# Two-layer modulated trunk: attention and pooling mixer, state-space mixer, squared-ReLU MLPs

A Trainium2 kernel in Tile, and a series of changes to it. Each change is traced through the code, then its result is given.

The kernel keeps 256 tokens of width 2048 in SBUF as two 128-row tiles and updates them through two mixers and two MLPs. In most of the large products each fp32 operand is split into a rounded `hi` part and a remainder `lo`, made by ScalarE and VectorE, and TensorE accumulates the products in five `accp` and three `misc` PSUM banks. Weights stream by DMA into the four-slot `raw` tag and are split into the four-slot `hi` and `lo` tags, while a `Feed` slips the modulation jobs (`ada_run`) between loads and fills the columns of `mod`. In the first MLP, `turn_out` transposes the normalised tokens into `h.xr`, and `up_wide` sweeps 16 k-tiles in two half rows each, with eight banks open. Semaphores follow from the recorded tile accesses; `issue_after` only shapes the order of issue.

## The inputs

The reference program's inputs, by name, type and shape:

~~~text
x: float32 [1, 256, 2048]
c: float32 [1, 2048]
ada_w: float32 [2, 2048, 12288]
ada_b: float32 [2, 12288]
norm_mix: float32 [2, 2048]
norm_ffn: float32 [2, 2048]
ffn_w1: float32 [2, 2048, 8192]
ffn_w2: float32 [2, 8192, 2048]
even_w_in: float32 [1, 2048, 5120]
pool_w: float32 [1, 4, 128, 128]
pool_scale: float32 [1, 512]
even_w_out: float32 [1, 1024, 2048]
ssm_w_in: float32 [1, 2048, 10304]
ssm_conv_w: float32 [1, 4, 6144]
ssm_conv_b: float32 [1, 6144]
ssm_dt_bias: float32 [1, 64]
ssm_a_log: float32 [1, 64]
ssm_d: float32 [1, 64]
ssm_norm: float32 [1, 4096]
ssm_w_out: float32 [1, 4096, 2048]
final_norm: float32 [2048]
~~~

## The kernel

This version passes the check below. Parts that the changes do not touch are left out, as marked.

~~~python
from contextlib import ExitStack, nullcontext
import concourse.bass as bass
import concourse.tile as tile
from concourse import mybir
from concourse.masks import make_identity
from concourse._compat import with_exitstack
F32 = mybir.dt.float32
F32R = mybir.dt.float32r
AF = mybir.ActivationFunctionType
ALU = mybir.AluOpType
PSUM = bass.MemoryType.PSUM
DRAM = bass.MemoryType.DRAM
P = 128
T = 256
D = 2048
KT = D // P
EPS = 1e-6
GROUPS = 8
WINDOWS = (2, 4, 8, 16)
ALIGN, ROOM = 256, 16
MOVING, PAIR, THREE = (0, 0), (16, 0), (16, 16)
C_NMIX, C_NFFN, C_FIN, C_ADAB = 0, 32, 64, 80
C_PSCALE = C_ADAB + 192
C_CW = C_PSCALE + 4
C_CB = C_CW + 192
C_SNORM = C_CB + 48
C_DTB = C_SNORM + 32
C_ALOG = C_DTB + 1
C_SKIP = C_ALOG + 64
C_ALL = C_SKIP + 64
@with_exitstack
def trunk(ctx, tc, xin, cb, fin, adaT, par, m0, m1, tri_in, icnt, pw_in,
          wvq, wu, wqk, wo, sdt, sx, sz_in, swo, w1, w1w, w2, out):
    nc = tc.nc
    V, S, G, PE, SP = nc.vector, nc.scalar, nc.gpsimd, nc.tensor, nc.sync
    const = ctx.enter_context(tc.tile_pool(name="const", bufs=1))
    wp = ctx.enter_context(tc.tile_pool(name="weights", bufs=4))
    tp = ctx.enter_context(tc.tile_pool(name="temps", bufs=2))
    sp = ctx.enter_context(tc.tile_pool(name="small", bufs=4))
    accp = ctx.enter_context(tc.tile_pool(name="accp", bufs=5, space=PSUM))
    misc = ctx.enter_context(tc.tile_pool(name="miscp", bufs=3, space=PSUM))
    dram = ctx.enter_context(tc.tile_pool(name="scratch", bufs=1, space=DRAM))
    ones = const.tile([P, P], F32, name="ones")
    V.memset(ones, 1.0)
    x = [const.tile([P, D], F32, name=f"x{c}") for c in range(2)]
    cond = const.tile([P, D], F32, name="cond", tag="cond")
# ... lines 47 to 50 left out
    prm = const.tile([P, C_ALL], F32, name="prm")
# ... lines 52 to 54 left out
    tri = const.tile([P, P], F32, name="tri")
    SP.dma_start(tri, tri_in)
    ident = const.tile([P, P], F32, name="ident")
    make_identity(nc, ident)
    mhalf = const.tile([P, 2], F32, name="mhalf")
    V.memset(mhalf, -0.5)
    def xb(b, c):
        return x[c][:, b * 512:(b + 1) * 512]
    def pcol(c, n=1):
        return prm[:, c:c + n]
    SH1, SC1, G1, SH2, SC2, G2 = range(6)
    acc_ada = [const.tile([P, 96], F32, name=f"ada{l}") for l in range(2)]
    mod = [[const.tile([P, KT], F32, name=f"mod{l}_{i}") for i in range(6)] for l in range(2)]
    def ada_tile(l, i, kt):
        raw = wp.tile([P, D], F32, name="raw")
        SP.dma_start(raw, adaT[l, i * KT + kt])
        V.scalar_tensor_tensor(raw, raw, 1.0, cond, op0=ALU.mult, op1=ALU.mult,
                               accum_out=acc_ada[l][:, i * KT + kt:i * KT + kt + 1])
    def ada_finish(l, i, k0, n):
        src = acc_ada[l][:, i * KT + k0:i * KT + k0 + n]
        bias = pcol(C_ADAB + l * 96 + i * KT + k0, n)
        dst = mod[l][i][:, k0:k0 + n]
        if i in (SC1, SC2):
            tmp = sp.tile([P, 4], F32, name="adatmp")
            V.scalar_tensor_tensor(tmp[:, 0:n], src, 1.0, bias, op0=ALU.add, op1=ALU.add)
            V.tensor_tensor(dst, tmp[:, 0:n], pcol((C_NMIX if i == SC1 else C_NFFN) + l * KT + k0, n), op=ALU.mult)
        else:
            V.tensor_tensor(dst, src, bias, op=ALU.add)
    def ada_jobs(l, kinds, n=4):
        jobs = []
        for k0 in range(0, KT, n):
            for kt in range(k0, k0 + n):
                for i in kinds:
                    jobs.append((l, i, kt, n if kt == k0 + n - 1 else 0))
        return jobs
    def ada_run(job):
        l, i, kt, n = job
        ada_tile(l, i, kt)
        if n:
            ada_finish(l, i, kt + 1 - n, n)
            if i in (G1, G2) and kt == KT - 1:
                gate_row(l, i)
    gate, rows = [None], {}
    def gate_row(l, i):
        ps = misc.tile([P, 512], F32, name="mp")
        PE.transpose(ps[0:KT, 0:P], mod[l][i], ident)
        row = tp.tile([P, P], F32, name="grow", tag="corr", bufs=1)
        S.activation(row[0:KT], ps[0:KT, 0:P], AF.Copy)
        dr = dram.tile([KT, P], F32, name=f"g_dr{l}{i}")
        S.dma_start(dr, row[0:KT])
        rows[l, i] = dr
    def load_gate(l, i, tile):
        gate[0] = tile
        SP.dma_start(tile, rows[l, i].partition_broadcast(P))
    def gb(b, g=None):
        g = gate[0][:, b * 4:(b + 1) * 4, :] if g is None else g
        return g.rearrange("p k f -> p (k f)")
    class Feed:
        def __init__(self, jobs, slots, wait=0):
            self.jobs, self.rate = list(jobs), len(jobs) / slots
            self.credit = -wait * self.rate
        def tick(self):
            self.credit += self.rate
            while self.jobs and self.credit >= 1.0 - 1e-9:
                self.credit -= 1.0
                ada_run(self.jobs.pop(0))
        def drain(self, cond=lambda job: True):
            while self.jobs and cond(self.jobs[0]):
                ada_run(self.jobs.pop(0))
    feed = [Feed([], 1)]
    def load(ap, nk, width, off=MOVING):
        raw = wp.tile([P, D], F32, name="raw")
        SP.dma_start(raw[:, 0:nk * width], ap)
        half = nk // 2
        parts = [split(wp, raw[:, s * half * width:(s + 1) * half * width], half, off) for s in range(2)]
        feed[0].tick()
        return parts
    def split(pool, src, rows, off=MOVING):
        n = src.shape[1]
        hi, lo = (pool.tile([P, D // 2 + ROOM], F32R, name=name, align_bytes=ALIGN)[:, o:o + n] for name, o in zip(("hi", "lo"), off))
        S.activation(hi, src, AF.Copy)
        V.tensor_tensor(lo, src, hi.bitcast(F32), op=ALU.subtract)
        return hi.rearrange("p (k w) -> p k w", k=rows), lo.rearrange("p (k w) -> p k w", k=rows), rows
    class Stream:
        def __init__(self, aps, width):
            self.aps, self.width, self.halves, self.raw = aps, width, [], None
        def half(self, i):
            while len(self.halves) <= i:
                n = len(self.halves)
                ap, nk = self.aps[n // 2]
                if n % 2 == 0:
                    self.raw = wp.tile([P, D], F32, name="raw")
                    SP.dma_start(self.raw[:, 0:nk * self.width], ap)
                size = nk // 2 * self.width
                self.halves.append(split(wp, self.raw[:, (n % 2) * size:(n % 2 + 1) * size], nk // 2, PAIR))
                if n % 2:
                    feed[0].tick()
            return self.halves[i]
    def load_row(ap, pool):
        raw = pool.tile([P, D // 2], F32, name="rawh")
        SP.dma_start(raw, ap)
        return split(wp, raw, 1, THREE)
    def mm(acc, hi, lo, r, first, last, one=False, skip=False):
        if one:
            PE.matmul(acc, hi, r[:, 0:T], start=first, stop=False, skip_group_check=skip)
            PE.matmul(acc, hi, r[:, T:2 * T], start=False, stop=False, skip_group_check=skip)
            PE.matmul(acc, lo, r[:, 0:T], start=False, stop=last, skip_group_check=skip)
        else:
            PE.matmul(acc, hi, r, start=first, stop=False)
            PE.matmul(acc[:, T:2 * T], lo, r[:, 0:T], start=False, stop=last)
    def mm_chunk(acc, hi, lo, r, c, first):
        def part(ap):
            return ap.rearrange("p (s c t) -> p s c t", s=2, c=2)[:, :, c, :]
        PE.matmul(part(acc), hi, part(r), start=first and c == 0, stop=False, skip_group_check=True)
        PE.matmul(acc[:, T + c * P:T + (c + 1) * P], lo, r[:, c * P:(c + 1) * P], start=False, stop=False, skip_group_check=True)
    def opening(h, stream, nt, extra=None):
        acc = [accp.tile([P, 512], F32, name="acc") for _ in range(nt)]
        def tiles(kt):
            hi, lo, n = stream.half(kt // 2)
            for t in range(nt):
                ts = slice(t * P, (t + 1) * P)
                yield acc[t], hi[:, kt % 2, ts], lo[:, kt % 2, ts], h(kt)
        for kt in range(8):
            if kt == 2:
                h.piece_of(1, 0)
            if kt == 6:
                h.piece_of(0, 1)
            for a, hi, lo, r in tiles(kt):
                mm_chunk(a, hi, lo, r, 0, kt == 0)
        if extra:
            extra = extra()
        for kt in range(8):
            if kt == 1:
                h.piece_of(1, 1)
            if kt in (2, 4, 6):
                stream.half(3 + kt // 2)
            if kt in (2, 6):
                h.piece(2 + kt // 4)
            for a, hi, lo, r in tiles(kt):
                mm_chunk(a, hi, lo, r, 1, False)
            if extra:
                extra(kt)
        for kt in range(8, KT):
            for a, hi, lo, r in tiles(kt):
                PE.matmul(a, hi, r, start=False, stop=False, skip_group_check=True)
                PE.matmul(a[:, T:2 * T], lo, r[:, 0:T], start=False, stop=(kt == KT - 1), skip_group_check=True)
            if extra:
                extra(kt)
        return acc
    def gemm_ws(aps, rhs, width):
        nt = width // P
        acc = [accp.tile([P, 512], F32, name="acc") for _ in range(nt)]
        kt = 0
        total = sum(n for _, n in aps)
        for ap, nk in aps:
            for hi, lo, n in load(ap, nk, width, PAIR):
                for t, j in [(t, j) for t in range(nt) for j in range(n)]:
                    k = kt + j
# ... lines 213 to 215 left out
        return acc
    def xs_step(acc, a, hi, lo, first, last, cs=(0, 1)):
        for c in cs:
            ah, al = a[:, c * P:(c + 1) * P], a[:, T + c * P:T + (c + 1) * P]
            PE.matmul(acc[c], ah, hi, start=first, stop=False)
            PE.matmul(acc[c], ah, lo, start=False, stop=False)
            PE.matmul(acc[c], al, hi, start=False, stop=last)
    def gemm_xs(aps, lhs, width, done=None, nx=None):
        acc = [accp.tile([P, 512], F32, name="acc") for _ in range(2)]
# ... lines 225 to 240 left out
        return acc
    def chunks(ap, n=4):
        return [(ap[c], n) for c in range(ap.shape[0])]
    def evac(ps, dst):
        S.activation(dst, ps[:, 0:T], AF.Copy)
        V.tensor_tensor(dst, ps[:, T:2 * T], dst, op=ALU.add)
    ssq = [None, None]
    def add_square(b, c):
        if ssq[0] is None:
            ssq[0] = sp.tile([P, 8], F32, name="ssq")
        sq = tp.tile([P, 512], F32, name="sq", tag="gt", bufs=3)
        S.activation(sq, xb(b, c), AF.Square, accum_out=ssq[0][:, b * 2 + c:b * 2 + c + 1])
    def rms_base(n=3):
        t = sp.tile([P, 2], F32, name="sst")
        V.tensor_tensor(t, ssq[0][:, 0:2], ssq[0][:, 2:4], op=ALU.add)
        if n == 3:
            V.tensor_tensor(t, t, ssq[0][:, 4:6], op=ALU.add)
        ssq[1] = sp.tile([P, 2], F32, name="ssb")
        V.tensor_scalar(ssq[1], t, 1.0 / D, EPS, op0=ALU.mult, op1=ALU.add)
    def rms(c, n=3):
        ms = sp.tile([P, 1], F32, name="ms")
        base = ssq[1][:, c:c + 1]
        if n == 2:
            V.scalar_tensor_tensor(ms, ssq[0][:, 4 + c:5 + c], 1.0 / D, base, op0=ALU.mult, op1=ALU.add)
            base = ms
        V.scalar_tensor_tensor(ms, ssq[0][:, 6 + c:7 + c], 1.0 / D, base, op0=ALU.mult, op1=ALU.add)
        if c:
            ssq[0] = None
        r = sp.tile([P, 1], F32, name="rc")
        G.tensor_tensor(r, ms, mhalf[:, 0:1], op=ALU.pow)
        return r
    class Hidden:
        def __init__(self, l, a, b, stream=None, pool=None, base=3):
            self.l, self.a, self.b, self.stream, self.base = l, a, b, stream, base
            self.r, self.h, self.ready = [None, None], [None] * 4, None
            self.xr = pool.tile([P, KT, T], F32, name="xr", bufs=1) if pool else None
        def start(self, c):
            self.r[c] = rms(c, self.base)
        def beside(self, k):
            if self.xr is not None:
                if k == 7:
                    self.turn_out(0, 0)
            elif k in (2, 4):
                self.stream.half(k // 2 - 1)
            elif k == 7:
                self.piece_of(0, 0)
                self.ready = self.scaled(1, 0, True)
        def tile(self, i):
            if self.h[i] is None:
                self.h[i] = const.tile([P, 4, 2 * T], F32R, name=f"h{i}", tag=f"h{i}", align_bytes=ALIGN)
            return self.h[i]
        def scaled(self, i, c, on_act):
            xr = tp.tile([P, 512], F32, name="xr", tag="gt", bufs=3)
            if on_act:
                S.activation(xr, xb(i, c), AF.Copy, scale=self.r[c])
            else:
                V.tensor_scalar(xr, xb(i, c), self.r[c], None, op0=ALU.mult)
            return xr
        def turned(self, i):
            xr = [self.scaled(i, c, c == 1) for c in range(2)]
            out = []
            for j in range(2):
                ps = misc.tile([P, 512], F32, name="mp")
                for k in range(2):
                    for c in range(2):
                        PE.transpose(ps[:, k * T + c * P:k * T + (c + 1) * P],
                                     xr[c][:, (j * 2 + k) * P:(j * 2 + k + 1) * P], ident)
                out.append(ps)
            return out
        def turned_of(self, i, c, on_act=True):
            xr, self.ready = self.ready or self.scaled(i, c, on_act), None
            ps = misc.tile([P, 512], F32, name="mp")
            for k in range(4):
                PE.transpose(ps[:, k * P:(k + 1) * P], xr[:, k * P:(k + 1) * P], ident)
            return ps
        def turn_out(self, i, c):
            ps = self.turned_of(i, c, i % 2 == 0)
            dst = self.xr[:, i * 4:(i + 1) * 4, c * P:(c + 1) * P]
            src = ps.rearrange("p (k t) -> p k t", k=4)
            if i % 2:
                S.activation(dst, src, AF.Copy)
            else:
                self.turned_last = V.tensor_copy(dst, src)
        def affine(self, kt):
            return mod[self.l][self.a][:, kt:kt + 1], mod[self.l][self.b][:, kt:kt + 1]
        def make(self, kt, t, hf=None):
            hf = hf or tp.tile([P, T], F32, name="hf", tag="hf")
            hv = self(kt)
            sc, bi = self.affine(kt)
            S.activation(hv[:, 0:T], t, AF.Identity, bias=bi, scale=sc)
            S.activation(hf, t, AF.Identity, bias=bi, scale=sc)
            V.tensor_tensor(hv[:, T:2 * T], hf, hv[:, 0:T].bitcast(F32), op=ALU.subtract)
            return hf
        def piece(self, i):
            for j, ps in enumerate(self.turned(i)):
                for k in range(2):
                    kt = i * 4 + j * 2 + k
                    self.modulate(kt, ps[:, k * T:(k + 1) * T], 0, T)
        def piece_of(self, i, c):
            ps = self.turned_of(i, c)
            for k in range(4):
                self.modulate(i * 4 + k, ps[:, k * P:(k + 1) * P], c * P, P)
        def modulate(self, kt, src, t0, n):
            hf = tp.tile([P, T], F32, name="hf", tag="hf")[:, 0:n]
            hv = self(kt)
            sc, bi = self.affine(kt)
            hi, lo = hv[:, t0:t0 + n], hv[:, T + t0:T + t0 + n]
            V.tensor_scalar(hf, src, sc, bi, op0=ALU.mult, op1=ALU.add)
            S.activation(hi, hf, AF.Copy)
            V.tensor_tensor(lo, hf, hi.bitcast(F32), op=ALU.subtract)
        def __call__(self, kt):
            return self.tile(kt // 4)[:, kt % 4, :]
    def gated(ps, b, c, g=None):
        t = tp.tile([P, 512], F32, name="gt", tag="gt", bufs=3)
        V.tensor_tensor(t, ps, gb(b, g), op=ALU.mult)
        return V.tensor_tensor(xb(b, c), xb(b, c), t, op=ALU.add)
    class Ending:
        def load(self):
            self.frow = const.tile([P, D], F32, name="cond", tag="cond")
            SP.dma_start(self.frow, fin.partition_broadcast(P))
        def weigh(self, b, c):
            V.tensor_tensor(xb(b, c), xb(b, c), self.frow[:, b * 512:(b + 1) * 512], op=ALU.mult)
        def beside(self, k):
            pass
        def start(self, c):
            r = rms(c)
            for b in (3, 0, 1, 2):
                o = self.out[c][:, b * 512:(b + 1) * 512]
                if b == 3:
                    V.scalar_tensor_tensor(o, xb(b, c), r, self.frow[:, b * 512:(b + 1) * 512], op0=ALU.mult, op1=ALU.mult)
                elif b == 2:
                    V.tensor_scalar(o, xb(b, c), r, None, op0=ALU.mult)
                else:
                    S.activation(o, xb(b, c), AF.Copy, scale=r)
                SP.dma_start(out[c, :, b * 512:(b + 1) * 512], o)
    def up_wide(h, jobs):
        for i in range(1, 4):
            h.turn_out(i, 0)
        for i in range(4):
            h.turn_out(i, 1)
        with tc.tile_pool(name="sweep1", bufs=4) as fp:
            acc = [accp.tile([P, 512], F32, name="acc") for _ in range(5)] + [misc.tile([P, 512], F32, name="mp") for _ in range(3)]
            for kt in range(KT):
                for half in range(2):
                    last = h.last_gate if 0 < 2 * kt + half < 4 else h.turned_last
                    if half == 0:
                        h.make(kt, h.xr[:, kt, :])
                    elif jobs:
                        with tc.issue_after(h.turned_last.ins):
                            ada_run(jobs.pop(0))
                    with tc.issue_after(last.ins) if kt + half else nullcontext():
                        hi, lo, _ = load_row(w1w[kt, :, half * 1024:(half + 1) * 1024], fp)
                    for j in range(8):
                        n = half * 8 + j
                        ts = slice(j * P, (j + 1) * P)
                        mm(acc[n // 2][:, (n % 2) * T:(n % 2 + 1) * T], hi[:, 0, ts], lo[:, 0, ts], h(kt),
                           kt == 0 and n % 2 == 0, kt == KT - 1, True, True)
        return acc
    def mlp(l, h, nx, wide=()):
        wacc = up_wide(h, list(wide)) if wide else None
        if wide:
            h.pools.close()
        with tc.tile_pool(name=f"mlp{l}", bufs=2) as mp:
            ym = [mp.tile([P, D], F32, name=f"ym{c}", bufs=1) for c in range(2)]
            hid = {}
            def new_hid(q, b):
                hid[q, b] = mp.tile([P, 4, 2 * T], F32R, name="hid", bufs=5, align_bytes=ALIGN)
                return hid[q, b]
            def new_z():
                return mp.tile([P, T], F32, name="z", bufs=3)
            def squared_relu(src, z, ht, t):
                hi, lo = ht[:, t, 0:T], ht[:, t, T:2 * T]
                S.activation(z, src, AF.Relu)
                S.activation(hi, z, AF.Square)
                S.activation(z, z, AF.Square)
                V.tensor_tensor(lo, z, hi.bitcast(F32), op=ALU.subtract)
            def up(q, b, first=False):
                acc = opening(h, h.stream, 4) if first else gemm_ws(chunks(w1[l, q * 4 + b]), h, 512)
                ht = new_hid(q, b)
                for t in range(4):
                    z = new_z()
                    evac(acc[t], z)
                    squared_relu(z, z, ht, t)
            def down(q, b):
                def done(acc, c):
                    gated(acc, b, c)
                    add_square(b, c)
                    if b == 3:
                        nx.start(c)
                    elif isinstance(nx, Ending):
                        nx.weigh(b, c)
                aps, lhs = chunks(w2[l, q, b]), lambda k: hid[q, k // 4][:, k % 4, :]
                if q == 3 and b == 3:
                    feed[0].drain()
                    rms_base()
                    gemm_xs(aps, lhs, 512, done, nx)
                    return
                acc = gemm_xs(aps, lhs, 512)
                for c in range(2):
# ... lines 440 to 442 left out
                    elif q < 3:
                        V.tensor_tensor(yv, acc[c], yv, op=ALU.add)
                        if q == 2:
                            V.tensor_tensor(yv, yv, gb(b), op=ALU.mult)
# ... lines 447 to 458 left out
            for q in range(4):
# ... lines 460 to 462 left out
                if q == 1:
                    feed[0].drain(lambda job: job[0] == l)
                    load_gate(l, G2, mp.tile([P, KT, P], F32, name="gate", bufs=1))
# ... lines 466 to 471 left out
    def mixer0(ctx0, jobs2, following):
        maskp = ctx0.enter_context(tc.tile_pool(name="maskp", bufs=1, side="right"))
        mask0 = maskp.tile([P, 384], F32, name="mask0")
        mask1 = maskp.tile([P, 768], F32, name="mask1")
        inv = maskp.tile([P, 4, 16], F32, name="inv")
        pw = maskp.tile([P, 4, P], F32, name="pw")
        with tc.tile_pool(name="sweep0", bufs=4) as fp:
# ... lines 479 to 484 left out
            vacc = [[(accp.tile([P, 512], F32, name="acc") if g * 2 + c < 5 else misc.tile([P, 512], F32, name="mp"))
                     for c in range(2)] for g in range(3)]
            qacc = [misc.tile([P, 512], F32, name="mp") for _ in range(2)]
            jobs = ada_jobs(0, (SC1, SH1), 1)
            full = {}
            def half_row(kt, half):
                raw = fp.tile([P, D // 2], F32, name="rawh")
# ... lines 492 to 521 left out
        with tc.tile_pool(name="mix0", bufs=2) as mp:
# ... lines 523 to 526 left out
            catp = ctx0.enter_context(tc.tile_pool(name="catp", bufs=1, side="right"))
            cat_a = catp.tile([P, 4, 2 * T], F32R, name="cat_a", align_bytes=ALIGN)
            cat_p = catp.tile([P, 4, 2 * T], F32R, name="cat_p", align_bytes=ALIGN)
            wins = [mp.tile([P, 16 + T], F32, name=f"win{i}", bufs=1) for i in range(4)]
# ... lines 531 to 533 left out
            for g in range(3):
                row = []
                for c in range(2):
                    v = mp.tile([P, 512], F32, name=f"v{g}{c}", bufs=1)
# ... lines 538 to 540 left out
            def head(pr, par, qk):
                hd = 2 * pr + par
                sl = slice(par * 64, par * 64 + 64)
                s0 = mp.tile([P, 384], F32, name="s0")
                s1 = mp.tile([P, 768], F32, name="s1")
                mx = mp.tile([P, 4], F32, name="mx")
                nb = mp.tile([P, 2], F32, name="nb")
                den = mp.tile([P, 2], F32, name="den")
                rden = mp.tile([P, 2], F32, name="rden")
                ps = misc.tile([P, 512], F32, name="mp")
                for g in range(3):
                    PE.matmul(ps[:, g * P:(g + 1) * P], qk[g][0][sl, 0:P], qk[g][1][sl, 0:P], start=True, stop=True)
                V.tensor_tensor_reduce(s0, ps[:, 0:384], mask0, scale=1.0, scalar=-3e38, op0=ALU.add, op1=ALU.max, accum_out=mx[:, 0:1])
                ps = misc.tile([P, 512], F32, name="mp")
                for g in range(2):
                    PE.matmul(ps[:, g * T:(g + 1) * T], qk[g][0][sl, P:T], qk[g][1][sl, :], start=True, stop=True)
                V.tensor_tensor_reduce(s1[:, 0:512], ps, mask1[:, 0:512], scale=1.0, scalar=-3e38, op0=ALU.add, op1=ALU.max, accum_out=mx[:, 1:2])
                ps = misc.tile([P, 512], F32, name="mp")
                PE.matmul(ps[:, 0:T], qk[2][0][sl, P:T], qk[2][1][sl, :], start=True, stop=True)
                V.tensor_tensor_reduce(s1[:, 512:768], ps[:, 0:T], mask1[:, 512:768], scale=1.0, scalar=-3e38, op0=ALU.add, op1=ALU.max, accum_out=mx[:, 2:3])
                V.tensor_scalar(nb[:, 0:1], mx[:, 0:1], -0.125, None, op0=ALU.mult)
                V.tensor_scalar(nb[:, 1:2], mx[:, 1:2], mx[:, 2:3], -0.125, op0=ALU.max, op1=ALU.mult)
# ... lines 563 to 567 left out
                pt = mp.tile([P, 9 * P], F32, name="pt")
# ... lines 569 to 574 left out
                for i0, i1 in ((0, 4), (4, 8), (8, 9)):
                    ps = misc.tile([P, 512], F32, name="mp")
# ... lines 577 to 580 left out
                o = misc.tile([P, 512], F32, name="mp")
                hs = slice(hd * 64, hd * 64 + 64)
                for g in range(3):
                    PE.matmul(o[sl, 0:T], vt[g][0][:, hs], pt[:, g * T:(g + 1) * T], start=(g == 0), stop=False)
                    PE.matmul(o[sl, P:T], vt[g][1][:, hs], pt[:, (6 + g) * P:(7 + g) * P], start=False, stop=(g == 2))
                S.activation(cat_a[sl, pr, 0:T], o[sl, 0:T], AF.Copy)
                V.tensor_tensor(cat_a[sl, pr, T:2 * T], o[sl, 0:T], cat_a[sl, pr, 0:T].bitcast(F32), op=ALU.subtract)
            feed[0] = Feed(jobs2, 29)
            tiles = []
            for b in range(6):
                if b:
                    acc = gemm_ws(chunks(wqk[b - 1]), h, 512)
                else:
                    acc = [qacc[t // 2][:, (t % 2) * T:(t % 2 + 1) * T] for t in range(4)]
                for t in range(4):
                    q = mp.tile([P, T], F32, name="qk", bufs=9)
                    if b:
                        evac(acc[t], q)
                    else:
                        S.activation(q, acc[t], AF.Copy)
                    tiles.append(q)
# ... lines 602 to 607 left out
            for gi in range(4):
# ... lines 609 to 611 left out
                for j in range(gi + 1):
                    n = wins[2 + j % 2]
                    V.tensor_tensor(n[:, 16:], s[:, 16:], s[:, 16 - (1 << j):16 + T - (1 << j)], op=ALU.add)
                    s = n
                d = mp.tile([P, T], F32, name="dif", bufs=1)
                V.scalar_tensor_tensor(d, s[:, 16:], 1.0 / WINDOWS[gi], u[:, 16:], op0=ALU.mult, op1=ALU.subtract)
                f = mp.tile([P, 16], F32, name="fix")
                V.tensor_tensor(f, s[:, 16:32], inv[:, gi, :], op=ALU.mult)
                V.tensor_tensor(d[:, 0:16], f, u[:, 16:32], op=ALU.subtract)
                ps = misc.tile([P, 512], F32, name="mp")
                PE.matmul(ps[:, 0:T], pw[:, gi, :], d, start=True, stop=True)
                scol = pcol(C_PSCALE + gi)
                S.activation(cat_p[:, gi, 0:T], ps[:, 0:T], AF.Copy, scale=scol)
                V.scalar_tensor_tensor(cat_p[:, gi, T:2 * T], ps[:, 0:T], scol, cat_p[:, gi, 0:T].bitcast(F32),
                                       op0=ALU.mult, op1=ALU.subtract)
        nx = following()
        for b0 in (0, 2):
            acc = [[accp.tile([P, 512], F32, name="acc") for _ in range(2)] for _ in range(2)]
            if b0 == 0:
                load_gate(0, G1, const.tile([P, KT, P], F32, name="gate", tag="h3", align_bytes=ALIGN))
            for i, cat in enumerate((cat_a, cat_p)):
                parts = []
                for b in (b0, b0 + 1):
                    parts.append(load(wo[b, i], 4, 512))
                if i and b0:
                    feed[0].drain()
                    rms_base(2)
                for cs in ((0,), (1,)) if i and b0 else ((0, 1),):
                    for b in (b0, b0 + 1):
                        for k in range(4):
                            if cs == (1,):
                                nx.beside((b - b0) * 4 + k)
                            hi, lo, n = parts[b - b0][k // 2]
                            xs_step(acc[b - b0], cat[:, k, :], hi[:, k % 2, :], lo[:, k % 2, :],
                                    i == 0 and k == 0, i == 1 and k == 3, cs)
                        if i:
                            for c in cs:
                                nx.last_gate = gated(acc[b - b0][c], b, c)
                                add_square(b, c)
                    if i and b0:
                        nx.start(cs[0])
        return nx
    pair = [0]
    def mixer1(h, nx):
        with tc.tile_pool(name="mix1", bufs=2) as mp:
            acc, first = dt_and_first(h, mp)
            H = 64
            def t64(name, tag, bufs):
                return mp.tile([P, T], F32, name=name, tag=tag, bufs=bufs)[0:H]
            v, s, s2, po = (t64(n, "bc", 4) for n in ("dt_v", "dt_s", "dt_s2", "dt_po"))
            av, e, aT = (t64(n, "xs", 5) for n in ("dt_av", "dt_e", "aT"))
            corr = tp.tile([P, T], F32, name="corr", bufs=1)
            S.activation(corr[0:H], acc[0:H, T:2 * T], AF.Copy)
            V.scalar_tensor_tensor(v, acc[0:H, 0:T], prm[0:H, C_DTB:C_DTB + 1], corr[0:H], op0=ALU.add, op1=ALU.add)
            S.activation(av, v, AF.Abs)
            S.activation(e, av, AF.Exp, scale=-1.0)
            V.tensor_scalar(s2, e, 2.0, None, op0=ALU.add)
            V.reciprocal(s, s2)
            V.tensor_tensor(s, s, e, op=ALU.mult)
            V.tensor_tensor(s2, s, s, op=ALU.mult)
            V.tensor_scalar(po, s2, 1.0 / 19.0, None, op0=ALU.mult)
            for n in (17, 15, 13, 11, 9, 7, 5, 3):
                V.scalar_tensor_tensor(po, po, 1.0 / n, s2, op0=ALU.add, op1=ALU.mult)
            V.scalar_tensor_tensor(po, po, 1.0, s, op0=ALU.add, op1=ALU.mult)
            S.activation(v, v, AF.Relu)
            V.scalar_tensor_tensor(v, po, 2.0, v, op0=ALU.mult, op1=ALU.add)
            ea = mp.tile([P, H], F32, name="ea", bufs=1)
            S.activation(ea, pcol(C_ALOG, H), AF.Exp)
            dtok, atok = [], []
            wend = mp.tile([P, H], F32, name="wend", bufs=1)
            expa = mp.tile([P, H], F32, name="expa", bufs=1)
            for c in range(2):
                ps = misc.tile([P, 512], F32, name="mp")
                PE.transpose(ps[:, 0:H], v[:, c * P:(c + 1) * P], ident[0:H, 0:H])
                dk = mp.tile([P, H], F32, name=f"dtok{c}", bufs=1)
                S.activation(dk, ps[:, 0:H], AF.Copy)
                da = mp.tile([P, H], F32, name="da", bufs=1)
                V.scalar_tensor_tensor(da, dk, -1.0, ea, op0=ALU.mult, op1=ALU.mult)
                ps = misc.tile([P, 512], F32, name="mp")
                PE.matmul(ps[:, 0:H], tri, da, start=True, stop=True)
                PE.matmul(ps[0:H, P:2 * P], da, tri, start=True, stop=True)
                if c == 0:
                    PE.matmul(ps[:, 2 * P:2 * P + H], ones, da, start=True, stop=True)
                ak = mp.tile([P, H], F32, name=f"atok{c}", bufs=1)
                S.activation(ak, ps[:, 0:H], AF.Copy)
# ... lines 697 to 705 left out
            a_dr = dram.tile([H, T], F32, name="a_dr")
            S.dma_start(a_dr, aT)
            def conv_silu(ps, ch, dst):
                xp = mp.tile([P, 3 + T], F32, name="xp")
                G.memset(xp[:, 0:3], 0.0)
                evac(ps, xp[:, 3:])
                cv = mp.tile([P, T], F32, name="cv")
                S.activation(cv, xp[:, 0:T], AF.Identity, bias=pcol(C_CB + ch), scale=pcol(C_CW + ch))
                for j in range(1, 4):
                    V.scalar_tensor_tensor(cv, xp[:, j:j + T], pcol(C_CW + j * 48 + ch), cv, op0=ALU.mult, op1=ALU.add)
                S.activation(dst, cv, AF.Silu)
            def b8(ap):
                return ap.unsqueeze(2).to_broadcast([P, 8, 64])
            def v8(ap):
                return ap.rearrange("p (h e) -> p h e", h=8)
            yn = {}
            def group(g):
                bt = mp.tile([P, T], F32, name="bc", tag="bc", bufs=4)
                ct = mp.tile([P, T], F32, name="bc", tag="bc", bufs=4)
                xs = [mp.tile([P, T], F32, name="xs", tag="xs", bufs=5) for _ in range(4)]
                hs = slice(g * 8, g * 8 + 8)
                em = []
                for c in range(2):
                    a = mp.tile([P, 8, P], F32, name="em", bufs=3)
# ... lines 730 to 738 left out
                ps = misc.tile([P, 512], F32, name="mp")
                for c in range(2):
                    PE.matmul(ps[:, c * P:(c + 1) * P], bt[:, c * P:(c + 1) * P], ct[:, c * P:(c + 1) * P], start=True, stop=True)
                cbm = mp.tile([P, 2, P], F32, name="cbm", bufs=1)
# ... lines 743 to 745 left out
                ps = misc.tile([P, 512], F32, name="mp")
                PE.transpose(ps[:, 0:P], bt[:, 0:P], ident)
                btok = mp.tile([P, P], F32, name="btok", bufs=1)
# ... lines 749 to 753 left out
                xe = mp.tile([P, 512], F32, name="xe", tag="xe", bufs=3)
                for c in range(2):
                    ps = misc.tile([P, 512], F32, name="mp")
                    for t in range(4):
                        PE.transpose(ps[:, t * P:(t + 1) * P], xs[t][:, c * P:(c + 1) * P], ident)
                    a = mp.tile([P, 512], F32, name="xdt")
# ... lines 760 to 762 left out
                    d = mp.tile([P, 512], F32, name="xd")
# ... lines 764 to 766 left out
                ps = misc.tile([P, 512], F32, name="mp")
                PE.matmul(ps, btok, xe, start=True, stop=True)
                hin = mp.tile([P, 512], F32, name="hin", tag="xe", bufs=3)
                S.activation(hin, ps, AF.Copy)
                yd = xd
                for c in range(2):
                    ps = misc.tile([P, 512], F32, name="mp")
# ... lines 774 to 776 left out
                ps = misc.tile([P, 512], F32, name="mp")
                PE.matmul(ps, ct[:, P:T], hin, start=True, stop=True)
                yo = mp.tile([P, 512], F32, name="yo", tag="xe", bufs=3)
# ... lines 780 to 782 left out
                if g == GROUPS - 1:
                    ynt = const.tile([P, 4, 2 * T], F32R, name="h3", tag="h3", align_bytes=ALIGN)
                else:
                    ynt = mp.tile([P, 4, 2 * T], F32R, name="yn", bufs=3, align_bytes=ALIGN)
                yn[g] = ynt
                ss = sp.tile([P, 2], F32, name="ss")
                for c in range(2):
                    sz = mp.tile([P, 512], F32, name="sz", tag="xe", bufs=3)
# ... lines 791 to 793 left out
                ms = sp.tile([P, 2], F32, name="ms")
                V.tensor_scalar(ms, ss, 1.0 / 512, EPS, op0=ALU.mult, op1=ALU.add)
                r = sp.tile([P, 2], F32, name="r")
# ... lines 797 to 799 left out
                for t in range(4):
                    ps = misc.tile([P, 512], F32, name="mp")
# ... lines 802 to 806 left out
            def w_out(j):
                for b in range(4):
                    if j == 3 and b == 3:
                        rms_base()
                    last = j == 3 and b == 3
                    def block_gate():
                        gt = mp.tile([P, 4, P], F32, name="gate", bufs=1)
                        SP.dma_start(gt, rows[1, G1][b * 4:(b + 1) * 4, :].partition_broadcast(P))
                        return gt
                    def done(acc, c):
                        gated(acc, b, c, gt)
                        if j == 3:
                            add_square(b, c)
                        if last:
                            nx.start(c)
                    aps, lhs = [(swo[j, b, i], 4) for i in range(2)], lambda k: yn[2 * j + k // 4][:, k % 4, :]
                    if last:
                        feed[0].drain()
                        gt = block_gate()
                        gemm_xs(aps, lhs, 512, done, nx)
                    else:
                        acc = gemm_xs(aps, lhs, 512)
                        gt = block_gate()
                        for c in range(2):
                            done(acc[c], c)
            for step in (0, 1, 2, "o0", 3, 4, "o1", 5, 6, 7, "o2", "o3"):
                if isinstance(step, int):
                    group(step)
                else:
                    w_out(int(step[1]))
    def dt_and_first(h, pool):
        def dt():
            raw = wp.tile([P, D], F32, name="raw")[:, 0:KT * 64]
            SP.dma_start(raw, sdt)
            dh, dl = (pool.tile([P, KT * 64], F32R, name=n, tag="em", bufs=3) for n in ("dh", "dl"))
            S.activation(dh, raw, AF.Copy)
            V.tensor_tensor(dl, raw, dh.bitcast(F32), op=ALU.subtract)
            acc = accp.tile([P, 512], F32, name="acc")
            box.append(acc)
            def step(kt):
                r, ks = h(kt), slice(kt * 64, (kt + 1) * 64)
                PE.matmul(acc[0:64], dh[:, ks], r, start=(kt == 0), stop=False)
                PE.matmul(acc[0:64, T:2 * T], dl[:, ks], r[:, 0:T], start=False, stop=(kt == KT - 1))
            return step
        box = []
        first = opening(h, h.stream, 3, dt)
        return box[0], first
    for b in range(4):
        for c in range(2):
            add_square(b, c)
    rms_base()
    jobs = ada_jobs(0, (SC2, SH2), 1)
    early = 18
    feed[0] = Feed([], 1)
    def wide_input():
        pools = ExitStack()
        h = Hidden(0, SC2, SH2, pool=pools.enter_context(tc.tile_pool(name="turn", bufs=1)), base=2)
        h.pools = pools
        return h
    h = mixer0(ada_jobs(0, (G1,)) + jobs[:early], wide_input)
    feed[0] = Feed(ada_jobs(0, (G2,)) + ada_jobs(1, (SC1, SH1)) + ada_jobs(1, (G1,)), 104)
    nx = Hidden(1, SC1, SH1, stream=Stream(chunks(sx[0, 0]), 384))
    mlp(0, h, nx, jobs[early:])
    feed[0] = Feed(ada_jobs(1, (SC2, SH2)), 90)
    h, nx = nx, Hidden(1, SC2, SH2, stream=Stream(chunks(w1[1, 0]), 512))
    mixer1(h, nx)
    feed[0] = Feed(ada_jobs(1, (G2,)), 40)
    mlp(1, nx, Ending())
def layout(inputs):
    import numpy as np
    a = {k: np.asarray(v) for k, v in inputs.items()}
    f32 = np.float32
    def cols(v):
        v = v.reshape(-1)
        return v.reshape(-1, P).T
    def blocks(w, order=None, width=512, nk=4):
        if order is not None:
            w = w[:, order]
        k, n = w.shape
        w = w.reshape(k // (P * nk), nk, P, n // width, width)
        return np.ascontiguousarray(w.transpose(3, 0, 2, 1, 4)).reshape(n // width, k // (P * nk), P, nk * width)
# ... lines 888 to 936 left out
_INS = ["xin", "cb", "fin", "adaT", "par", "m0", "m1", "tri", "icnt", "pw", "wvq", "wu", "wqk", "wo", "sdt", "sx", "sz", "swo", "w1", "w1w", "w2"]
def kernel(**inputs):
# ... lines 939 to 944 left out
    for name in _INS:
        arr = np.ascontiguousarray(ins[name])
        arrays[f"in_{name}_dram"] = arr
        args.append(nc.dram_tensor(f"in_{name}_dram", arr.shape, mybir.dt.from_np(arr.dtype), kind="ExternalInput").ap())
    out = nc.dram_tensor("out_0_dram", (2, P, D), F32, kind="ExternalOutput").ap()
# ... lines 950 to 955 left out
~~~

## The check

Each version is built for the chip and then run in the instruction-level simulator with its race detector on. The run must end, and the outputs must be finite and agree with the reference within bounds. A version can fail by a data race (a PSUM bank conflict among them), a semaphore race, a deadlock, NaN or inf, wrong values, a read of memory that it has not written, or a refusal by the build. The simulator fills memory that was never written with NaN and refuses most reads of bytes that still belong to an earlier tile. Tile gives a tile its slot at its first write; tiles of one tag take their slots in the order in which the code first writes them, while other ready work may be reordered; a deadlock over slots is found when the kernel is built.

## Change 1, to the kernel above

~~~diff
--- before.py
+++ after.py
@@ -1,4 +1,4 @@
-from contextlib import ExitStack, nullcontext
+from contextlib import ExitStack
 import concourse.bass as bass
 import concourse.tile as tile
 from concourse import mybir
@@ -163,10 +163,11 @@
             PE.matmul(acc, hi, r, start=first, stop=False)
             PE.matmul(acc[:, T:2 * T], lo, r[:, 0:T], start=False, stop=last)
     def mm_chunk(acc, hi, lo, r, c, first):
-        def part(ap):
-            return ap.rearrange("p (s c t) -> p s c t", s=2, c=2)[:, :, c, :]
-        PE.matmul(part(acc), hi, part(r), start=first and c == 0, stop=False, skip_group_check=True)
-        PE.matmul(acc[:, T + c * P:T + (c + 1) * P], lo, r[:, c * P:(c + 1) * P], start=False, stop=False, skip_group_check=True)
+        rh, rl = r[:, c * P:(c + 1) * P], r[:, T + c * P:T + (c + 1) * P]
+        out = acc[:, c * P:(c + 1) * P]
+        PE.matmul(out, hi, rh, start=first and c == 0, stop=False, skip_group_check=True)
+        PE.matmul(out, hi, rl, start=False, stop=False, skip_group_check=True)
+        PE.matmul(out, lo, rh, start=False, stop=False, skip_group_check=True)
     def opening(h, stream, nt, extra=None):
         acc = [accp.tile([P, 512], F32, name="acc") for _ in range(nt)]
         def tiles(kt):
@@ -353,7 +354,7 @@
     def gated(ps, b, c, g=None):
         t = tp.tile([P, 512], F32, name="gt", tag="gt", bufs=3)
         V.tensor_tensor(t, ps, gb(b, g), op=ALU.mult)
-        return V.tensor_tensor(xb(b, c), xb(b, c), t, op=ALU.add)
+        V.tensor_tensor(xb(b, c), xb(b, c), t, op=ALU.add)
     class Ending:
         def load(self):
             self.frow = const.tile([P, D], F32, name="cond", tag="cond")
@@ -382,14 +383,12 @@
             acc = [accp.tile([P, 512], F32, name="acc") for _ in range(5)] + [misc.tile([P, 512], F32, name="mp") for _ in range(3)]
             for kt in range(KT):
                 for half in range(2):
-                    last = h.last_gate if 0 < 2 * kt + half < 4 else h.turned_last
                     if half == 0:
                         h.make(kt, h.xr[:, kt, :])
                     elif jobs:
                         with tc.issue_after(h.turned_last.ins):
                             ada_run(jobs.pop(0))
-                    with tc.issue_after(last.ins) if kt + half else nullcontext():
-                        hi, lo, _ = load_row(w1w[kt, :, half * 1024:(half + 1) * 1024], fp)
+                    hi, lo, _ = load_row(w1w[kt, :, half * 1024:(half + 1) * 1024], fp)
                     for j in range(8):
                         n = half * 8 + j
                         ts = slice(j * P, (j + 1) * P)
@@ -585,7 +584,7 @@
                     PE.matmul(o[sl, P:T], vt[g][1][:, hs], pt[:, (6 + g) * P:(7 + g) * P], start=False, stop=(g == 2))
                 S.activation(cat_a[sl, pr, 0:T], o[sl, 0:T], AF.Copy)
                 V.tensor_tensor(cat_a[sl, pr, T:2 * T], o[sl, 0:T], cat_a[sl, pr, 0:T].bitcast(F32), op=ALU.subtract)
-            feed[0] = Feed(jobs2, 29)
+            feed[0] = Feed(jobs2, 31)
             tiles = []
             for b in range(6):
                 if b:
@@ -646,7 +645,7 @@
                                     i == 0 and k == 0, i == 1 and k == 3, cs)
                         if i:
                             for c in cs:
-                                nx.last_gate = gated(acc[b - b0][c], b, c)
+                                gated(acc[b - b0][c], b, c)
                                 add_square(b, c)
                     if i and b0:
                         nx.start(cs[0])
@@ -856,7 +855,7 @@
             add_square(b, c)
     rms_base()
     jobs = ada_jobs(0, (SC2, SH2), 1)
-    early = 18
+    early = 20
     feed[0] = Feed([], 1)
     def wide_input():
         pools = ExitStack()
~~~

The change splits each `mm_chunk` product into three matmuls on one 128-column slice, drops the ordering edges on the `w1w` row loads and on `last_gate`, and sets `Feed(jobs2, 31)` and `early = 20`. Two things are to be checked: whether columns `T:2 * T` of `acc` have clear written-bits when `opening` first writes them at `kt` 8, and whether unordered `load_row` splits get `hi`/`lo` slots without deadlock.

At `kt` 0, `start=first and c == 0` is set on `acc[:, 0:128]`, an output of 128 partitions. The Trainium skill's page "PSUM — Partial Sum Buffer" states that this clears the bits of the whole 2 KiB bank in every quadrant written, and that a later matmul without the flag overwrites where a bit is clear. Chunk 0 then sets bits only in columns 0 to 127 and chunk 1 in 128 to 255. So at `kt` 8 `PE.matmul(a, hi, r, start=False, ...)` adds in columns 0 to 255 and overwrites 256 to 511. `evac` sums both halves, and each product counts once.

Each `load_row` takes one of four `hi` and one of four `lo` slots. Before row 0, all four belong to the `wo` halves of `b0` 2, `i` 1, last read by the `cs == (1,)` matmuls. Row 4 waits for row 0's matmuls, those for `make`, and that for `turn_out`, which takes `gt`, `mp` and `xr` slots and none of a row's. Every wait points to earlier code, so no circle closes. The feed now holds 36 jobs, the 16 of `G1` first, at 36/31 per `load`: 14 of the 20 `wqk` ticks set `rows[0, G1]` before `load_gate`, the `SC2` and `SH2` columns for `kt` 0 to 9 are finished by `feed[0].drain()` at the latest, and the pair for `kt` 10 + q is complete at trip 2q + 1, before its `make`.

Verdict: it passes the check.

Result: the version passed the check.

## Change 2, to the kernel above

~~~diff
--- before.py
+++ after.py
@@ -1,4 +1,4 @@
-from contextlib import ExitStack, nullcontext
+from contextlib import ExitStack
 import concourse.bass as bass
 import concourse.tile as tile
 from concourse import mybir
@@ -353,7 +353,7 @@
     def gated(ps, b, c, g=None):
         t = tp.tile([P, 512], F32, name="gt", tag="gt", bufs=3)
         V.tensor_tensor(t, ps, gb(b, g), op=ALU.mult)
-        return V.tensor_tensor(xb(b, c), xb(b, c), t, op=ALU.add)
+        V.tensor_tensor(xb(b, c), xb(b, c), t, op=ALU.add)
     class Ending:
         def load(self):
             self.frow = const.tile([P, D], F32, name="cond", tag="cond")
@@ -382,14 +382,12 @@
             acc = [accp.tile([P, 512], F32, name="acc") for _ in range(5)] + [misc.tile([P, 512], F32, name="mp") for _ in range(3)]
             for kt in range(KT):
                 for half in range(2):
-                    last = h.last_gate if 0 < 2 * kt + half < 4 else h.turned_last
                     if half == 0:
                         h.make(kt, h.xr[:, kt, :])
                     elif jobs:
                         with tc.issue_after(h.turned_last.ins):
                             ada_run(jobs.pop(0))
-                    with tc.issue_after(last.ins) if kt + half else nullcontext():
-                        hi, lo, _ = load_row(w1w[kt, :, half * 1024:(half + 1) * 1024], fp)
+                    hi, lo, _ = load_row(w1w[kt, :, half * 1024:(half + 1) * 1024], fp)
                     for j in range(8):
                         n = half * 8 + j
                         ts = slice(j * P, (j + 1) * P)
@@ -856,7 +854,7 @@
             add_square(b, c)
     rms_base()
     jobs = ada_jobs(0, (SC2, SH2), 1)
-    early = 18
+    early = 20
     feed[0] = Feed([], 1)
     def wide_input():
         pools = ExitStack()
~~~

The change removes the `issue_after` edges around `load_row` in `up_wide`, stops `gated` returning its instruction, and raises `early` from 18 to 20. Two things are to be checked: whether the `rawh`, `hi` and `lo` slots can always be released when row splits may be scheduled before the gating and turning work, and whether `ada_run` fills each `SC2` and `SH2` column of `mod` before `make` reads it.

A row takes one of four `rawh` buffers, freed by its own `S.activation(hi, src, AF.Copy)` and `lo` subtraction, and one `hi` and one `lo` slot, freed by its eight `mm` calls. When row 0 comes, the four `hi` slots hold the `wo` halves of `b0` 2, `i` 1, so a row can split only after `cs == (1,)` matmuls release one. Row 4 waits for row 0's products, which wait for `make`, `turn_out`, `nx.start(1)` and `gated`. Those take `gt`, `hf`, `mp`, `xr`, `h0` and small tiles, never a row's slot, so each wait leads to earlier code. `nx.last_gate` now stores `None`, and no printed line reads it.

`ada_jobs(0, (SC2, SH2), 1)` lists two jobs per `kt`, each finishing its own column. `jobs[:20]` covers `kt` 0 to 9, and `feed[0].drain()` in `mixer0` empties the feed before `up_wide`. The other 12 run one per trip at `half` 1: the pair for `kt` 10 + q is complete at trip 2q + 1. For q up to 5 that is below 10 + q, so every column is written before its `make`.

Verdict: it passes the check.

Result: the version passed the check.

## Change 3, to the kernel above

~~~diff
--- before.py
+++ after.py
@@ -388,8 +388,7 @@
                     elif jobs:
                         with tc.issue_after(h.turned_last.ins):
                             ada_run(jobs.pop(0))
-                    with tc.issue_after(last.ins) if kt + half else nullcontext():
-                        hi, lo, _ = load_row(w1w[kt, :, half * 1024:(half + 1) * 1024], fp)
+                    hi, lo, _ = load_row(w1w[kt, :, half * 1024:(half + 1) * 1024], fp)
                     for j in range(8):
                         n = half * 8 + j
                         ts = slice(j * P, (j + 1) * P)
~~~

The change calls `load_row` in `up_wide` without the `issue_after` block, so the row splits are no longer held behind `last_gate` or `turned_last`. Two things are to be checked: whether every `hi` and `lo` slot taken by an early row split is freed by matmuls that can still proceed, and whether the `rawh` loads and splits remain ordered by tracked data dependencies alone.

The tags `hi` and `lo` have four slots each, and a row uses one of each. The last loads before `up_wide`, `wo` at `b0` 2 and `i` 1, give four halves, which hold all four slots until their `cs == (1,)` matmuls are done. A row therefore cannot take a slot that those matmuls still need. Rows 0 to 3 may then split early; row 4 waits for row 0's eight `mm` calls. These need `h(0)`, made from `h.xr[:, 0, :]`, hence `turn_out(0, 0)` and `turn_out(0, 1)`, which draw on `gt` and `mp` slots and on no row. Nothing that frees a slot waits for a later row.

`SP.dma_start(raw, ap)` writes `rawh`; `S.activation(hi, src, AF.Copy)` reads it; `V.tensor_tensor(lo, src, hi.bitcast(F32), op=ALU.subtract)` reads it and `hi`; the matmuls read `hi` and `lo`. Each step names the tile the step before wrote, so each is a recorded dependency. The removed block added only an order of issue on VectorE, the engine of `last`, and carried no data: the rows neither read nor write `x` or `h.xr`.

Verdict: it passes the check.

Result: the version passed the check.

## Change 4, on top of change 2

~~~diff
--- before.py
+++ after.py
@@ -353,7 +353,7 @@
     def gated(ps, b, c, g=None):
         t = tp.tile([P, 512], F32, name="gt", tag="gt", bufs=3)
         V.tensor_tensor(t, ps, gb(b, g), op=ALU.mult)
-        V.tensor_tensor(xb(b, c), xb(b, c), t, op=ALU.add)
+        return V.tensor_tensor(xb(b, c), xb(b, c), t, op=ALU.add)
     class Ending:
         def load(self):
             self.frow = const.tile([P, D], F32, name="cond", tag="cond")
@@ -583,7 +583,7 @@
                     PE.matmul(o[sl, P:T], vt[g][1][:, hs], pt[:, (6 + g) * P:(7 + g) * P], start=False, stop=(g == 2))
                 S.activation(cat_a[sl, pr, 0:T], o[sl, 0:T], AF.Copy)
                 V.tensor_tensor(cat_a[sl, pr, T:2 * T], o[sl, 0:T], cat_a[sl, pr, 0:T].bitcast(F32), op=ALU.subtract)
-            feed[0] = Feed(jobs2, 29)
+            feed[0] = Feed(jobs2, 31)
             tiles = []
             for b in range(6):
                 if b:
@@ -644,7 +644,7 @@
                                     i == 0 and k == 0, i == 1 and k == 3, cs)
                         if i:
                             for c in cs:
-                                nx.last_gate = gated(acc[b - b0][c], b, c)
+                                gated(acc[b - b0][c], b, c)
                                 add_square(b, c)
                     if i and b0:
                         nx.start(cs[0])
~~~

The change makes `gated` return its final instruction again, stops storing that result in `nx.last_gate`, and spreads `jobs2` over 31 feed slots instead of 29. Two things are to be checked: whether `gate_row` has set `rows[0, G1]` by the time `load_gate` reads it at the slower rate, and whether no remaining code reads `last_gate`.

`jobs2` holds 16 `G1` jobs followed by `jobs[:20]`, 36 in all, so each `tick` earns 36/31 of a job. Every `load` ticks once. The five `gemm_ws(chunks(wqk[b - 1]), h, 512)` calls load four chunks each, 20 ticks, for `KT` 16. After 13 ticks 15 jobs have run and after 14 ticks 16, so the job with `kt == KT - 1` calls `gate_row` and sets `rows[0, G1]` inside the fourth of those calls. `load_gate(0, G1, ...)` stands after all five. With the four loads of `wu`, the eight `wo` loads bring the ticks to 32 and the jobs to 36, so the jobs for `kt` 8 and 9 have run ahead of `feed[0].drain()`, before `up_wide` reads their columns.

In the version it starts from, `up_wide` calls `load_row` with no ordering block and computes no `last`. Its only `issue_after` names `h.turned_last.ins`, which `turn_out` sets for even `i`. The attribute `last_gate` has no printed reader, and the callers of `gated` in `mixer0`, `down` and `w_out` discard its value. The returned instruction therefore orders nothing.

Verdict: it passes the check.

Result: the version passed the check.

## Change 5, to the kernel above

~~~diff
--- before.py
+++ after.py
@@ -376,8 +376,7 @@
     def up_wide(h, jobs):
         for i in range(1, 4):
             h.turn_out(i, 0)
-        for i in range(4):
-            h.turn_out(i, 1)
+        h.turn_out(0, 1)
         with tc.tile_pool(name="sweep1", bufs=4) as fp:
             acc = [accp.tile([P, 512], F32, name="acc") for _ in range(5)] + [misc.tile([P, 512], F32, name="mp") for _ in range(3)]
             for kt in range(KT):
~~~

The change replaces the four `turn_out(i, 1)` calls at the head of `up_wide` with the single call `h.turn_out(0, 1)`. Two things are to be checked: whether columns `P:2 * P` of `h.xr` are written for every `kt` that `make` reads, and whether `h.turned_last` still names an instruction behind which the row splits and `ada_run` jobs can be queued without deadlock.

`turn_out(i, c)` writes `self.xr[:, i * 4:(i + 1) * 4, c * P:(c + 1) * P]`, four k-tiles by 128 columns, so filling `xr` takes eight calls. `beside` makes `turn_out(0, 0)` at `k` 7, the first loop makes `(1, 0)` to `(3, 0)`, and the new line makes `(0, 1)`: five calls. Columns 128 to 255 of k-tiles 4 to 15 have no writer, 6,144 bytes per partition.

`make(kt, h.xr[:, kt, :])` hands all 256 columns to two `S.activation` calls. Trips 0 to 3 find both halves. At `kt` 4 the read covers 128 written and 128 unwritten columns. `xr` comes from the pool `turn`, opened by `following()` after the `mix0` block has ended, in space that block gave back. These bytes still belong to an earlier tile, and the read is refused; a chip would modulate stale data.

`h.turned_last` is the `V.tensor_copy` of `turn_out(0, 1)`. It needs `r[1]`, a `gt` slot and an `mp` bank, nothing from a row split or an `ada_run` in the sweep, so queueing behind it closes no circle. The fault is the missing half of `xr`.

Verdict: it reads memory that it has not written, or goes out of bounds.

Result: the version read memory that it had not written, or went out of bounds.

~~~text
RuntimeError: Attempt to read data for sbuf tensor xr_2774 (id: 475) accessed memory that's potentially conflicting with
  - v00_1086 (line 536, id: 226)
~~~

## Change 6, to the kernel above

~~~diff
--- before.py
+++ after.py
@@ -585,7 +585,7 @@
                     PE.matmul(o[sl, P:T], vt[g][1][:, hs], pt[:, (6 + g) * P:(7 + g) * P], start=False, stop=(g == 2))
                 S.activation(cat_a[sl, pr, 0:T], o[sl, 0:T], AF.Copy)
                 V.tensor_tensor(cat_a[sl, pr, T:2 * T], o[sl, 0:T], cat_a[sl, pr, 0:T].bitcast(F32), op=ALU.subtract)
-            feed[0] = Feed(jobs2, 29)
+            feed[0] = Feed(jobs2, 31)
             tiles = []
             for b in range(6):
                 if b:
~~~

The change spreads the `jobs2` feed in `mixer0` over 31 slots instead of 29, so each `tick` earns less credit. Two things are to be checked: whether the last `G1` job has run and set `rows[0, G1]` before `load_gate(0, G1, ...)` is reached, and whether all remaining jobs are drained before `make` reads their columns of `mod`.

`jobs2` has 16 `G1` jobs first and `jobs[:18]` after them, 34 in all, and `Feed` runs them in list order. Each `load` ticks once and now earns 34/31 of a job. The five `gemm_ws(chunks(wqk[b - 1]), h, 512)` calls load four chunks of four k-tiles each, 20 ticks. After 14 ticks 15 jobs have run, and after 15 ticks 16. That sixteenth job has `kt == KT - 1`, so it finishes its four columns and calls `gate_row`, which stores `rows[0, G1]`. `load_gate(0, G1, ...)` follows all 20 loads, so its key exists, and the DMA it issues depends on the recorded write of `dr`.

With the four loads of `wu`, the eight loads of the `wo` loops make 32 ticks, which brings the count to all 34 jobs. None remains; the last four were the `SC2` and `SH2` jobs for `kt` 7 and 8. At `b0` 2, `i` 1 the line `feed[0].drain()` would run any job still left, before `rms_base(2)` and before `up_wide` is called. `make` is the first reader of these columns, so each is written ahead of it whatever the rate.

Verdict: it passes the check.

Result: the version passed the check.
